# A change to a kernel

A Trainium2 kernel in raw Bass. Each change is traced through the code before it is run; then its result is given, and at the end why.

## The inputs

From the reference program:

~~~python
D_MODEL = 1024
BATCH = 1
SEQ = 128
DEPTH = 1
DEC_BATCH = 1
DEC_SEQ = 1024
PAST_LEN = 128
GRID_W = 64
HEAD_DIM = 64
ATTN_WIDTH = D_MODEL // 2
N_HEADS = ATTN_WIDTH // HEAD_DIM
N_KV_HEADS = max(N_HEADS // 4, 1)
Q_PER_KV = N_HEADS // N_KV_HEADS
KV_WIDTH = N_KV_HEADS * HEAD_DIM
CONV_WIDTH = D_MODEL - ATTN_WIDTH
CONV_K = 3
WINDOW = 128
BLOCK = 128
ROPE_BASE = 10000.0
AXIS_DIM = HEAD_DIM // 2
N_FREQ = AXIS_DIM // 2
N_GROUPS = 4
EXPERTS_PER_GROUP = 8
N_EXPERTS = N_GROUPS * EXPERTS_PER_GROUP
TOP_K = 2
D_EXPERT = D_MODEL // 4
IN_WIDTH = ATTN_WIDTH + 2 * KV_WIDTH + 3 * CONV_WIDTH
EPS = 1e-6
NEG = -1e30
SCALE = HEAD_DIM ** -0.5
kernel_name = "hybrid_swa_shortconv_hmoe_diffusion_step"
_drawn_inputs = setup_inputs
def setup_inputs(seed: int = 0) -> dict:
    key = jax.random.key(seed)
    ks = jax.random.split(key, 32)
    f32 = jnp.float32
    def nrm(k, shape, scale):
        return jax.random.normal(k, shape, f32) * scale
    L, D = DEPTH, D_MODEL
    return {
        "x_prompt": nrm(ks[0], (BATCH, SEQ, D), 1.0),
        "x_sample": nrm(ks[1], (DEC_BATCH, DEC_SEQ, D), 1.0),
        "cache_k": nrm(ks[2], (DEC_BATCH, DEPTH, PAST_LEN, N_KV_HEADS, HEAD_DIM), 1.0),
        "cache_v": nrm(ks[3], (DEC_BATCH, DEPTH, PAST_LEN, N_KV_HEADS, HEAD_DIM), 1.0),
        "c": nrm(ks[4], (DEC_BATCH, D), 1.0),
        "c_ctx": nrm(ks[5], (D,), 1.0),
        "w_mod": nrm(ks[6], (L, D, 6 * D), 0.5 * D ** -0.5),
        "b_mod": nrm(ks[7], (L, 6 * D), 0.02),
        "norm1_g": 1.0 + nrm(ks[8], (L, D), 0.02),
        "w_in": nrm(ks[9], (L, D, IN_WIDTH), D ** -0.5),
        "conv_w": nrm(ks[10], (L, CONV_K, CONV_WIDTH), CONV_K ** -0.5),
        "conv_b": nrm(ks[11], (L, CONV_WIDTH), 0.02),
        "sink": nrm(ks[12], (L, N_HEADS), 0.5),
        "attn_out_g": 1.0 + nrm(ks[13], (L, ATTN_WIDTH), 0.02),
        "conv_out_g": 1.0 + nrm(ks[14], (L, CONV_WIDTH), 0.02),
        "w_o": nrm(ks[15], (L, ATTN_WIDTH + CONV_WIDTH, D), (ATTN_WIDTH + CONV_WIDTH) ** -0.5),
        "norm2_g": 1.0 + nrm(ks[16], (L, D), 0.02),
        "w_coarse": nrm(ks[17], (L, D, N_GROUPS), D ** -0.5),
        "b_coarse": nrm(ks[18], (L, N_GROUPS), 0.01),
        "w_fine": nrm(ks[19], (L, D, N_EXPERTS), D ** -0.5),
        "b_fine": nrm(ks[20], (L, N_EXPERTS), 0.01),
        "w_gate": nrm(ks[21], (L, N_EXPERTS, D, D_EXPERT), D ** -0.5),
        "w_up": nrm(ks[22], (L, N_EXPERTS, D, D_EXPERT), D ** -0.5),
        "w_down": nrm(ks[23], (L, N_EXPERTS, D_EXPERT, D), D_EXPERT ** -0.5),
        "final_g": 1.0 + nrm(ks[24], (D,), 0.02),
    }
def setup_inputs(seed=0):
    import zlib
    import numpy as np
    out = dict(_drawn_inputs(seed))
    spreads = {}
    factors = {'norm1_g': 3.063,
     'conv_b': 8.0,
     'sink': 64.0,
     'attn_out_g': 8.0,
     'conv_out_g': 5.815,
     'norm2_g': 3.738,
     'b_coarse': 6.193,
     'b_fine': 8.0,
     'final_g': 8.106,
     'cache_k': 8.0,
     'cache_v': 8.0}
    for name, (base, spread) in spreads.items():
        noise = np.random.default_rng([zlib.crc32(name.encode()), seed]).standard_normal(out[name].shape)
        drawn = base * np.exp(spread * noise) if base else spread * noise
        out[name] = __import__('jax').numpy.asarray(drawn.astype(out[name].dtype))
    for name, factor in factors.items():
        out[name] = (out[name] * factor).astype(out[name].dtype)
    return out
~~~

## The kernel

This version passes the check below. Parts that the changes do not touch are left out, as marked.

~~~python
import concourse.bass as bass
from concourse import mybir
from contextlib import ExitStack
import numpy as np
P = 128
D = 1024
KD = D // P
N_LAT, N_CTX = 1024, 128
T = N_LAT + N_CTX
NT = T // P
NB = N_LAT // P
HD = 64
KV = 2
QG = 4
H = KV * QG
CG = 4
# ... lines 17 to 21 left out
IN_CHUNKS = 3 * CG + QG + 2
# ... lines 23 to 30 left out
def build(nc, a):
# ... lines 32 to 47 left out
    class Chain:
        def __init__(self, eng, name):
            self.eng, self.sem, self.count = eng, sem(name), 0
        def link(self, ins):
            ins.then_inc(self.sem, 1)
            self.count = self.count + 1
            self.eng.wait_ge(self.sem, self.count)
# ... lines 55 to 65 left out
    with root:
        sb = allocator(root)
        PS = root.enter_context(nc.psum_tensor("PS", [P, 8, 512], F32))
        ident = sb("ident", [P, P])
# ... lines 70 to 73 left out
        before = sb("before", [P, P])
# ... lines 75 to 85 left out
        cat = sb24("cat", [P, KD, T])
# ... lines 87 to 98 left out
        with ExitStack() as same:
            wmh = allocator(same)("wmh", [P, 2, 4 * T])
        h_hi = sb12("h_hi", [P, KD, T], F32R)
        with ExitStack() as same:
            xs = allocator(same)("xs", [P, NT, D])
        h_lo = sb12("h_lo", [P, KD, T], F32R)
# ... lines 105 to 135 left out
        s_wlo = sem("s_wlo")
        s_proj = sem("s_proj")
        s_xin = sem("s_xin")
        s_taken = sem("s_taken")
        s_wmb = sem("s_wmb")
        s_gemv2 = sem("s_gemv2")
        s_modp2 = sem("s_modp2")
        s_tap = sem("s_tap")
        s_y0 = sem("s_y0")
        s_ctx = sem("s_ctx")
        s_table = sem("s_table")
        s_raw = sem("s_raw")
        s_rot = sem("s_rot")
        s_rope = sem("s_rope")
        s_turned = sem("s_turned")
        s_nat = sem("s_nat")
# ... lines 152 to 156 left out
        kT = sb23("kT", [P, T])
        v_nat = sb23("v_nat", [P, NT, P])
        ckT = sb23("ckT", [P, P])
        cv = sb23("cv", [P, P])
        qT = cat[:, 0:QG, :]
        with ExitStack() as st:
# ... lines 163 to 170 left out
            work = [sb2(f"work{i}", [P, T]) for i in range(3)]
            rope_rot = sb2("rope_rot", [P, P])
# ... lines 173 to 177 left out
            wms = [wm] + [wmh[:, i, 0:KD * 512].rearrange("p (k n) -> p k n", k=KD)
                          for i in range(2)]
            def turned_rows(t):
                return PS[:, 2 * (t % 2):2 * (t % 2) + 2, :].rearrange("p a (k t) -> p (a k) t", k=4)
            cosT = wm[:, 0:2, :].rearrange("p a n -> p (a n)")
            sinT = wm[:, 2:4, :].rearrange("p a n -> p (a n)")
            xin_sb, u_sb, y_sb = work
            ck_raw = wm[:, 4, 0:P]
            nat = wm[:, 5, 0:P]
# ... lines 187 to 192 stand in the diff
            def groups(ap):
                return ap.rearrange("p (g n) -> p g n", g=TG)
            with nc.Block() as block:
                @block.sync
                def _(sp):
                    def first_slice(s):
                        if s == 3:
                            sp.wait_ge(s_gemv, 1)
                        sp.dma_start(wms[s % 3][:], a["w_mod"][s]).then_inc(s_wm[s % 3], 16)
                    def chunk(n):
                        if n >= 2:
                            sp.wait_ge(s_wlo, n - 1)
# ... lines 205 to 212 left out
                    def rows_in(part):
                        tiles_in = slice([0, 2, 5][part], [2, 5, 9][part])
                        sp.dma_start(xs[:, tiles_in, :], a["x_all"][:, tiles_in, :]
                                     ).then_inc(s_xload[part], 16)
                    sp.dma_start(craw[:], a["cvec"]).then_inc(s_cvec, 16)
                    rows_in(0)
                    sp.dma_start(ident[:], a["ident"]).then_inc(s_ident, 16)
# ... lines 220 to 233 left out
                    sp.dma_start(rope_rot[:], a["rope_rot"]).then_inc(s_ctx, 16)
                    sp.dma_start(cv[:], a["cache_v"]).then_inc(s_ctx, 16)
                    for n in range(2, IN_CHUNKS):
                        chunk(n)
                        if n - 1 < NEXTRA:
                            later_slice(n - 1)
                        if n == 12:
                            sp.wait_ge(s_gemv2, NEXTRA)
                            sp.dma_start(cosT, a["cos"]).then_inc(s_table, 16)
                            sp.dma_start(sinT, a["sin"]).then_inc(s_table, 16)
                            sp.dma_start(ck_raw, a["cache_k"]).then_inc(s_table, 16)
                    sp.wait_ge(s_nat, 5)
                    sp.dma_start(a["new_k"], nat[:, 0:P]).then_inc(s_kvout, 16)
                    sp.dma_start(a["new_v"], v_nat[:, NB, :]).then_inc(s_kvout, 16)
                    sp.wait_ge(s_ctx, 32)
                    sp.wait_ge(s_kvout, 32)
                @block.gpsimd
                def _(pool):
                    pool.wait_ge(s_modp2, NEXTRA)
# ... lines 253 to 261 left out
                    pool.tensor_tensor(fold[:, :, 0:2, :], fold[:, :, 0:2, :], fold[:, :, 2:4, :],
                                       ALU.add).then_inc(s_folding, 1)
                    pool.wait_ge(s_folding, 1)
                    pool.tensor_tensor(folded[:], fold[:, :, 0, :], fold[:, :, 1, :],
                                       ALU.add).then_inc(s_folding, 1)
                    pool.wait_ge(s_folding, 2)
                    gain = norm2_fold[64:96, :].unsqueeze(1).to_broadcast([32, 2, 32])
                    pool.tensor_tensor(fold[64:96, :, 2, :], folded[64:96, :, :], gain,
                                       ALU.mult).then_inc(s_folding, 1)
                    pool.wait_ge(s_folding, 3)
                    pool.tensor_tensor(folded[64:96, :, :], fold[64:96, :, 2, :], gain,
                                       ALU.add).then_inc(s_folding, 1)
# ... lines 274 to 283 left out
                def _(act):
# ... lines 285 to 306 left out
                    def h_high(k):
                        for c, tok in enumerate(KINDS):
# ... lines 309 to 323 left out
                    for half in range(2):
                        act.wait_ge(s_s1, 4 * half + 4)
                        for k in range(4 * half, 4 * half + 4):
                            h_high(k)
                    def take_xin(g):
                        act.wait_ge(s_proj, 3 * g + 1)
                        if g:
                            act.wait_ge(s_taken, 2 * g - 1)
                        act.activation(groups(xin_sb[:]), banks(3 * g % 2), ACT.Copy
                                       ).then_inc(s_xin, 1)
                    for n in range(2, NCONV):
# ... lines 335 to 340 left out
                        if n % 3 == 2:
                            act.wait_ge(s_taken, 2 * g + 1)
                            act.activation(y_sb[:], u_sb[:], ACT.Identity, bias=conv_b[:, g:g + 1],
                                           scale=conv_w[:, 3 * g + 1:3 * g + 2]).then_inc(s_y0, 1)
                    high(NCONV)
                    for n in range(NCONV, IN_CHUNKS + 1):
                        if n + 1 < IN_CHUNKS:
                            high(n + 1)
                        if n > NCONV:
# ... lines 350 to 360 stand in the diff
                def _(dve):
                    dve.memset(c_pad[:], 0.0).then_inc(s_fill, 1)
                    dve.memset(eps_col[:], EPS).then_inc(s_fill, 1)
                    dve.memset(ones[:], 1.0).then_inc(s_fill, 1)
                    dve.memset(modA[:], 0.0).then_inc(s_fill, 1)
                    dve.memset(mods[:], 0.0).then_inc(s_fill, 1)
                    def norm(t):
                        b = t % 2
                        dve.wait_ge(s_std, t + 1)
# ... lines 370 to 373 left out
                        dve.tensor_scalar(xn[b][:], xs[:, t, :], ssq[b][:, 0:1], None,
                                          ALU.mult).then_inc(s_xn, 1)
                    def low(n):
                        dve.wait_ge(s_whi, n + 1)
                        dve.tensor_tensor(w_lo[n % 2][:], w_raw[n % 2][:], raw(w_hi[n % 2][:]),
                                          ALU.subtract).then_inc(s_wlo, 1)
# ... lines 380 to 383 left out
                    def mod_row(s, bank):
                        dve.wait_ge(s_gemv, s + 1)
                        dve.tensor_tensor(modA[:, s * 512:s * 512 + 512], PS[:, bank, :],
                                          modA[:, s * 512:s * 512 + 512], ALU.add).then_inc(s_modp, 1)
                    def scales(half):
                        dve.wait_ge(s_mcol, 2 * half + 2)
                        mcol = PS[:, 6 + half, 0:32].rearrange("p (k c) -> p c k", c=2)
                        ks = slice(4 * half, 4 * half + 4)
                        for c in range(2):
                            dve.scalar_tensor_tensor(s1[:, c, ks], mcol[:, c, 8 + 4 * half:12 + 4 * half],
                                                     1.0, norm1_col[:, ks], ALU.add, ALU.mult
                                                     ).then_inc(s_s1, 1)
                            dve.tensor_copy(sh1[:, c, ks], mcol[:, c, ks]).then_inc(s_s1, 1)
                    def h_low(k):
                        h_now = work[1 + k % 2]
                        for c, tok in enumerate(KINDS):
                            dve.tensor_scalar(h_now[:, tok], cat[:, k, tok], s1[:, c, k:k + 1],
                                              sh1[:, c, k:k + 1], ALU.mult, ALU.add
# ... lines 402 to 416 left out
                    low(0)
# ... lines 418 to 424 left out
                    low(1)
# ... lines 426 to 433 left out
                    def keep_slice(m):
                        dve.wait_ge(s_gemv2, m + 1)
                        dst = mods[:, m * 512:m * 512 + 512]
                        dve.tensor_tensor(dst, PS[:, 6, :], dst, ALU.add).then_inc(s_modp2, 1)
                    for n in range(2, NCONV):
                        g = n // 3
                        if n % 3:
                            low(n)
                        if n - 2 < NEXTRA:
                            keep_slice(n - 2)
                        if n % 3 == 2:
                            dve.wait_ge(s_xin, g + 1)
                            dve.wait_ge(s_proj, n)
                            dve.tensor_tensor(groups(u_sb[:]), banks((n - 1) % 2),
                                              groups(xin_sb[:]), ALU.mult).then_inc(s_taken, 1)
                            dve.wait_ge(s_y0, g + 1)
                            w0, w2 = conv_w[:, 3 * g:3 * g + 1], conv_w[:, 3 * g + 2:3 * g + 3]
                            for m, (lo, hi, off, w) in enumerate([
                                    (1, N_LAT, -1, w0), (N_LAT + 1, T, -1, w0),
                                    (0, N_LAT - 1, 1, w2), (N_LAT, T - 1, 1, w2)]):
                                if m:
                                    dve.wait_ge(s_tap, 4 * g + m)
                                dve.scalar_tensor_tensor(
                                    y_sb[:, lo:hi], u_sb[:, lo + off:hi + off], w,
                                    y_sb[:, lo:hi], ALU.mult, ALU.add).then_inc(s_tap, 1)
                            low(n + 1)
                            dve.wait_ge(s_tap, 4 * g + 4)
                            dve.wait_ge(s_proj, n + 1)
                            dve.tensor_tensor(groups(cat[:, QG + g, :]), banks(n % 2),
# ... lines 463 to 498 stand in the diff
                        b = t % 2
                        pe.wait_ge(s_xn, t + 1)
                        if t >= 2:
                            pe.wait_ge(s_keptd if t % 2 else s_kept, t // 2)
                        cols = xn[b][:].rearrange("p (q k) -> p k q", k=KD)
                        for k in range(KD):
                            last = pe.transpose(PS[:, 2 * b + k // 4, (k % 4) * P:(k % 4 + 1) * P],
                                                cols[:, k, :], ident[:])
# ... lines 507 to 522 left out
                    def products(n, k):
                        b = n % 2
                        for g in range(TG):
                            o = PS[:, 3 * b + g, 0:TGN]
                            tok = slice(g * TGN, (g + 1) * TGN)
                            pe.matmul(o, w_hi[b][:, k, :], h_hi[:, k, tok],
                                      start=k == 0, stop=False)
                            pe.matmul(o, w_hi[b][:, k, :], h_lo[:, k, tok],
                                      start=False, stop=False)
                            last = pe.matmul(o, w_lo[b][:, k, :], h_hi[:, k, tok],
                                             start=False, stop=k == KD - 1)
                        if k == KD - 1:
                            last.then_inc(s_proj, 1)
                    def project(n):
                        pe.wait_ge(s_wlo, n + 1)
                        for k in range(KD):
                            products(n, k)
                    def slice_sum(m):
                        pe.wait_ge(s_wmb, 16 * (m + 1))
                        if m:
                            pe.wait_ge(s_modp2, m)
# ... lines 544 to 549 left out
                    for t in range(5):
                        turn(t)
                    pe.wait_ge(s_cpad, 1)
                    mod_sum(0, 4)
                    turn(5)
                    turn(6)
# ... lines 556 to 558 left out
                    turn(7)
                    turn(8)
# ... lines 561 to 564 left out
                    for k in range(KD):
                        pe.wait_ge(s_hlo, k + 1)
                        if k == 0:
                            pe.wait_ge(s_wlo, 1)
                        products(0, k)
                        if k == 0:
                            pe.wait_ge(s_wlo, 2)
                        if k < KD - 2:
                            products(1, k)
# ... lines 574 to 580 left out
                    for k in range(KD - 2, KD):
                        products(1, k)
                    slice_sum(0)
                    for n in range(2, NCONV):
                        g = n // 3
                        if n % 3 == 0:
                            pe.wait_ge(s_taken, 2 * g - 1)
                        if n % 3 == 1:
                            pe.wait_ge(s_taken, 2 * g)
                        if n % 3 == 2:
                            pe.wait_ge(s_xin, g + 1)
# ... lines 592 to 629 stand in the diff
        s_exp = sem("s_exp")
        s_inv = sem("s_inv")
        s_pT = sem("s_pT")
        s_pTs = [sem(f"s_pTs{v}") for v in range(KV)]
        s_pv = sem("s_pv")
        s_spread = sem("s_spread")
        s_spreadout = sem("s_spreadout")
        s_o = sem("s_o")
        s_wo = [sem(f"s_wo{i}") for i in range(2)]
# ... lines 639 to 647 left out
        with ExitStack() as st:
# ... lines 649 to 657 left out
            inv_row = sb3("inv_row", [P, QG * P])
            probs = [sb3(f"probs{i}", [P, 4 * P + 1]) for i in range(4)]
            pT = [sb3(f"pT{i}", [P, 4, KV, QG, P]) for i in range(2)]
            NBLK = NT
            NSTEP = NBLK * QG
# ... lines 663 to 666 left out
            def mask_of(b):
                first = 0 if 0 < b < NB else 4 * P
                return band[:, first:first + chunks_of(b) * P]
            with nc.Block() as block:
# ... lines 671 to 679 left out
                def _(pool):
                    for c in range(KD):
# ... lines 682 to 684 left out
                        pool.tensor_scalar(wo_g[:], wo_raw[c % 2][:], out_g[:, c:c + 1], 1.0,
                                           ALU.mult, ALU.mult).then_inc(s_wog, 1)
                        pool.wait_ge(s_wog, c + 1)
                        pool.tensor_scalar(wo_hi[:, c, :], wo_g[:], 1.0, 1.0, ALU.mult,
                                           ALU.mult).then_inc(s_wohi, 1)
# ... lines 690 to 693 left out
                def _(act):
                    def weigh(m, v):
                        b, slot, q = m // QG, 2 * (m % QG) + v, 2 * m + v
# ... lines 697 to 705 left out
                    def take(m):
                        b, j, n = m // QG, m % QG, chunks_of(m // QG)
# ... lines 708 to 717 left out
                    for s in range(NSTEP + 4):
# ... lines 719 to 723 left out
                        if s % QG == 3 and s >= QG:
                            take_inv(s // QG - 1)
                @block.vector
                def _(dve):
                    dve.wait_ge(s_sink, 32)
                    dve.tensor_scalar(neg_sink[:], neg_sink[:], -1.0, None, ALU.mult
# ... lines 730 to 734 left out
                    def negate(m, v):
                        b, slot, q = m // QG, 2 * (m % QG) + v, 2 * m + v
# ... lines 737 to 740 left out
                        dve.tensor_tensor_reduce(
                            out=scores[:, slot, 1:wide + 1], in0=PS[:, 2 * (m % 2) + v, 0:wide],
                            in1=mask_of(b), scale=-SCALE, scalar=neg_sink[:, slot:slot + 1],
                            op0=ALU.add, op1=ALU.min,
# ... lines 745 to 776 left out
                def _(pe):
# ... lines 778 to 792 left out
                    def turn(m, v):
# ... lines 794 to 802 left out
                    def values(b, c):
                        n = chunks_of(b)
                        if c == 0:
                            for v in range(KV):
                                pe.wait_ge(s_pTs[v], QG * (b + 1))
# ... lines 808 to 904 left out
        with ExitStack() as st:
# ... lines 906 to 996 left out
            def mix_gpsimd(pool):
                pool.memset(w_rt[:], 0.0).then_inc(s_clear4, 1)
                def fold_squares(t):
                    pool.wait_ge(s_csq, t + 1)
                    four = csq[:].rearrange("p (g c) n -> p g c n", g=2)
                    pool.tensor_tensor(four[:, :, 0:2, :], four[:, :, 0:2, :],
                                       four[:, :, 2:4, :], ALU.add).then_inc(s_folded, 1)
# ... lines 1004 to 1011 left out
                for n in range(3):
                    pool.indirect_dma_start(
                        out=xrows[:, n, :], out_offset=None, in_=h2_rows,
                        in_offset=bass.IndirectOffsetOnAxis(tabg[:, n:n + 1].bitcast(U32), 0),
                        bounds_check=T - 1, oob_is_err=False).then_inc(s_gx[n], 16)
# ... lines 1017 to 1105 left out
            def mix_vector(dve):
                chain.eng = dve
                link = chain.link
                def low(t):
                    dve.wait_ge(s_chi, t + 1)
                    if t >= 2:
                        dve.wait_ge(s_main, t - 1)
                    dve.tensor_tensor(cat_lo[t % 2][:], tile(cat, t), raw(cat_hi[t % 2][:]),
                                      ALU.subtract).then_inc(s_clo, 1)
# ... lines 1115 to 1119 left out
                def combine(t, c, n, conv, cols, ks):
# ... lines 1121 to 1123 left out
                    dve.scalar_tensor_tensor(conv[0], conv[1], grs[:, 1:2], conv[2],
                                             ALU.mult, ALU.add).then_inc(s_comb, 1)
# ... lines 1126 to 1131 left out
                    dve.tensor_tensor(tile(cat, t)[:, ks, :], chunks(mix[:, cols]),
                                      chunks(xt[t % 2][:, cols]), ALU.add).then_inc(s_x2, 1)
                def modulate(t, c, n, cols, ks):
                    dve.wait_ge(s_xr, t + 1)
                    dve.scalar_tensor_tensor(chunks(h2[t % 2][:, cols]), tile(cat, t)[:, ks, :],
                                             xss[:, 2:3], chunks(rows[:, c, 2, cols]),
                                             ALU.mult, ALU.mult).then_inc(s_h2a, 1)
                    dve.wait_ge(s_h2a, n + 1)
                    dve.tensor_tensor(h2[t % 2][:, cols], h2[t % 2][:, cols], rows[:, c, 1, cols],
                                      ALU.add).then_inc(s_h2, 1)
# ... lines 1142 to 1159 left out
                def logit(t, bank):
                    dve.wait_ge(s_route, t + 1)
                    dve.tensor_tensor(logits[:, t:t + 1, :], PS[:, bank:bank + 1, 0:NROUTE],
                                      b_rt[:].unsqueeze(1), ALU.add).then_inc(s_logit, 1)
# ... lines 1164 to 1175 left out
                def choose(b):
# ... lines 1177 to 1196 left out
                    dve.tensor_tensor(both[:, tiles, :], oh[:, 0, tiles, :], oh[:, 1, tiles, :],
                                      ALU.add).then_inc(s_both, 1)
# ... lines 1199 to 1243 left out
                def add_table(b):
# ... lines 1245 to 1248 left out
                    else:
                        dve.wait_ge(s_tabread, b)
                        dve.tensor_tensor(tabacc[:], PS[:, 7, TABLE:TABLE + 2 * NE], tabacc[:],
                                          ALU.add).then_inc(s_tabread, 1)
# ... lines 1253 to 1281 left out
                dve.tensor_scalar(xss[:, 4:5], xss[:, 0:1], 1.0 / D, float(EPS),
                                  ALU.mult, ALU.add).then_inc(s_bias, 1)
# ... lines 1284 to 1317 left out
            def mix_tensor(pe):
# ... lines 1319 to 1351 left out
                def turn(t):
# ... lines 1353 to 1435 left out
                placed(PS[:, 1, 0:NE], 3, slice(0, 1), first=False).then_inc(s_tabps, 1)
                pe.wait_ge(s_gate, 4)
                placed(PS[:, 2, 0:NE], 2, slice(1, 2), final=False)
                placed(PS[:, 2, 0:NE], 3, slice(1, 2), first=False).then_inc(s_gatesum, 1)
# ... lines 1440 to 1475 left out
        with ExitStack() as st:
# ... lines 1477 to 1512 left out
            with nc.Block() as block:
# ... lines 1514 to 1562 left out
                def _(pool):
                    mix_gpsimd(pool)
                    pool.wait_ge(s_tab, 4)
                    def gather(n):
                        if n >= 3:
                            pool.wait_ge(s_turnx, n - 2)
                        pool.indirect_dma_start(
                            out=xrows[:, n % 3, :], out_offset=None, in_=h2_rows,
                            in_offset=bass.IndirectOffsetOnAxis(tabg[:, n:n + 1].bitcast(U32), 0),
                            bounds_check=T - 1, oob_is_err=False).then_inc(s_gx[n % 3], 16)
# ... lines 1573 to 1589 left out
                    def one_round(r):
                        pool.wait_ge(s_tab, 4 * r + 8)
                        pool.sem_inc(s_pass, 1)
                        def one_expert(e, m):
# ... lines 1594 to 1597 left out
                            pool.indirect_dma_start(
                                out=xrows[:, 0, :], out_offset=None, in_=h2_rows,
                                in_offset=bass.IndirectOffsetOnAxis(oid[:, 0:1].bitcast(U32), 0),
                                bounds_check=T - 1, oob_is_err=False).then_inc(s_gx[0], 16)
# ... lines 1602 to 1688 left out
                def _(dve):
# ... lines 1690 to 1692 left out
                    link = chain.link
                    def low(n, h):
                        dve.wait_ge(s_hi, 2 * n + h + 1)
                        dve.tensor_tensor(gu_lo[:, n % 3, h, :], w_gu[:, n % 3, h, :],
                                          raw(gu_hi[n % 2][:, h, :]), ALU.subtract
                                          ).then_inc(s_lo, 1)
# ... lines 1699 to 1716 left out
                    def out(n):
                        dve.wait_ge(s_blend, n + 1)
                        dve.wait_ge(s_down, n + 1)
                        dve.tensor_tensor(halves(yrows[:, n % 2, :]), PS[:, 5:7, :],
                                          halves(yrows[:, n % 2, :]), ALU.mult).then_inc(s_y, 1)
# ... lines 1722 to 1725 left out
                    def read_table(done):
                        dve.wait_ge(s_tabps, done + 2)
                        dve.tensor_scalar(empty[:], PS[:, 7, 0:NE], 0.0, float(BIG), ALU.is_equal,
                                          ALU.mult).then_inc(s_empty, 1)
                        dve.wait_ge(s_empty, done)
                        dve.scalar_tensor_tensor(tab[:], PS[:, 7, 0:NE], -1.0, empty[:], ALU.add,
                                                 ALU.add).then_inc(s_tab, 1)
# ... lines 1733 to 1764 left out
                    def one_round(r):
# ... lines 1766 to 1772 left out
                        def one_expert(e, m):
# ... lines 1774 to 1796 left out
                            dve.tensor_tensor(halves(yrows[:, 0, :]), PS[:, 5:7, :],
                                              halves(yrows[:, 0, :]), ALU.mult).then_inc(s_y, 1)
# ... lines 1799 to 1802 left out
                    def combine(t):
                        x, first = yt[:, t, 0, :].rearrange("p (k n) -> p k n", k=KD), None
                        if t in DVE_SUMS:
                            dve.wait_ge(s_yt[t], 16)
                            dve.tensor_tensor(yt[:, t, 0, :], yt[:, t, 0, :], yt[:, t, 1, :],
                                              ALU.add).then_inc(s_dsum, 1)
                            dve.wait_ge(s_dsum, DVE_SUMS.index(t) + 1)
                            first = x
                        else:
                            dve.wait_ge(s_sum, PE_SUMS.index(t) + 1)
                            first = PS[:, 2 * (t % 4):2 * (t % 4) + 2, :].rearrange(
# ... lines 1814 to 1816 left out
                    def finish(t):
# ... lines 1818 to 1820 left out
                        dve.scalar_tensor_tensor(yt[:, t, 0, :], yt[:, t, 0, :], fss[:, t, 2:3],
                                                 fg[:], ALU.mult, ALU.mult).then_inc(s_fin, 1)
# ... lines 1823 to 1829 left out
                def _(pe):
# ... lines 1831 to 1843 left out
                    def products(o, hi, lo, x, h):
                        for k in range(4):
                            cols = slice(k * 2 * FE, (k + 1) * 2 * FE)
                            kk = 4 * h + k
                            pe.matmul(o, xT_hi[:, x, kk, :], hi[:, cols], start=kk == 0, stop=False)
                            pe.matmul(o, xT_hi[:, x, kk, :], lo[:, cols], start=False, stop=False)
                            last = pe.matmul(o, xT_lo[:, x, kk, :], hi[:, cols], start=False,
                                             stop=kk == KD - 1)
                        return last
                    def gate_up(n, h):
# ... lines 1854 to 1856 left out
                        elif h == 0 or n == 0:
# ... lines 1858 to 1860 left out
                        products(PS[:, n % 2, :], gu_hi[n % 2][:, h, :], gu_lo[:, n % 3, h, :],
                                 n % 2, h).then_inc(s_gu, 1)
                    def turn_a(n):
# ... lines 1864 to 1867 left out
                        for c in range(FC):
                            o = n % 2 * FE + c * P
                            last = pe.transpose(PS[:, 2, o:o + P], cols[:, c, :], ident[:])
                        last.then_inc(s_turna, 1)
                    def down(n):
# ... lines 1873 to 1876 left out
                        for half in range(2):
                            for c in range(FC):
                                cols = slice(c * D + half * 512, c * D + half * 512 + 512)
                                last = pe.matmul(PS[:, 5 + half, :], aT[:, n % 2, c, :],
# ... lines 1881 to 1904 left out
                    def one_round(r):
                        pe.wait_ge(s_match, 2 * r + PLACED + 2)
                        table()
                        def one_expert(e, m):
                            pe.wait_ge(s_gx[0], 16 * LAP + 16 * m + 16)
                            cols = xrows[:, 0, :].rearrange("p (q k) -> p k q", k=KD)
                            for k in range(KD):
                                last = pe.transpose(PS[:, 3 + k // 4, (k % 4) * P:(k % 4 + 1) * P],
                                                    cols[:, k, :], ident[:])
# ... lines 1914 to 1916 left out
                            for h in range(2):
                                last = products(PS[:, 0, :], gu_hi[0][:, h, :], gu_lo[:, 0, h, :],
# ... lines 1919 to 1922 left out
                            for c in range(FC):
                                last = pe.transpose(PS[:, 2, c * P:(c + 1) * P], acols[:, c, :],
                                                    ident[:])
# ... lines 1926 to 1928 left out
                            for half in range(2):
                                for c in range(FC):
                                    cols = slice(c * D + half * 512, c * D + half * 512 + 512)
                                    last = pe.matmul(PS[:, 5 + half, :], aT[:, 0, c, :],
# ... lines 1933 to 1940 left out
                    for t in PE_SUMS:
# ... lines 1942 to 1944 left out
                        for half in range(2):
                            for k in range(TOPK):
                                last = pe.matmul(PS[:, 2 * (t % 4) + half, :], ident[:],
                                                 yt[:, t, k, half * 512:half * 512 + 512],
# ... lines 1949 to 1952 left out
def kernel(**inputs):
    from concourse import bacc
    from concourse.bass_utils import run_bass_kernel_spmd
    x = {k: np.asarray(v) for k, v in inputs.items()}
    def cols(v, n=P):
        return v.reshape(-1, n).T
    pair = np.concatenate([np.r_[g * HD:(g + 1) * HD, (QG + g) * HD:(QG + g + 1) * HD]
                           for g in range(QG)])
    aw, kvw, cw = H * HD, KV * HD, CG * P
    conv0 = aw + 2 * kvw
# ... lines 1963 to 1969 stand in the diff
        return np.concatenate([head, v[:, 2 * D:]], axis=1)
    w_mod = by_chunk(x["w_mod"][0]).reshape(P, KD, MODS, 512).transpose(2, 0, 1, 3)
    w_o = x["w_o"][0][np.concatenate([pair, np.arange(aw, aw + cw)])].reshape(KD, P, D)
    percol = np.concatenate([
        x["norm1_g"][0].reshape(P, KD),
        x["conv_w"][0].reshape(3, CG, P).transpose(2, 1, 0).reshape(P, 3 * CG),
        cols(x["conv_b"][0]),
        cols(x["attn_out_g"][0][pair]), cols(x["conv_out_g"][0])], axis=1)
    f = np.float32
    freq = (f(10000.0) ** (-np.arange(16, dtype=f) / f(16))).astype(f)
    tok = np.arange(N_LAT)
    ang = np.stack([(tok // 64).astype(f)[:, None] * freq, (tok % 64).astype(f)[:, None] * freq])
    ang = np.concatenate([ang, ang], axis=2).transpose(0, 2, 1).reshape(HD, N_LAT)
    cos, sin = (np.tile(fn(ang).astype(f), (KV, 1)) for fn in (np.cos, np.sin))
    rot = np.zeros((P, P), f)
# ... lines 1985 to 1988 left out
    q, m = np.arange(P)[:, None], np.arange(P)[None, :]
    free, before, after = np.zeros((P, P)), np.where(m >= q, 0, NEG), np.where(m <= q, 0, NEG)
    band = np.concatenate([free, before, free, after, free, free, after], axis=1).astype(f)
    selcol = np.zeros((P, 2), f)
# ... lines 1993 to 1995 left out
    row_id = ((np.arange(NT)[None, None, :] * P + np.arange(P)[:, None, None]) * TOPK
              + np.arange(TOPK)[None, :, None] + 1).astype(f)
    slot_id = np.tile(np.arange(P, dtype=f), (P, 1))
    w_gu = np.concatenate([x["w_gate"][0].reshape(NE, P, KD, FE),
                           x["w_up"][0].reshape(NE, P, KD, FE)], axis=3)
    w_gu = w_gu.reshape(NE, P, 2, KD * FE).transpose(0, 2, 1, 3)
    erow = np.stack([np.arange(NE), np.arange(NE) // PER_GROUP]).astype(f)
    arrays = {
        "x_all": np.concatenate([x["x_sample"][0], x["x_prompt"][0]]).reshape(NT, P, D
                                                                              ).transpose(1, 0, 2),
        "cvec": np.stack([x["c"][0], x["c_ctx"]], axis=1).reshape(P, KD, 2),
        "w_mod": w_mod, "b_mod": np.repeat(by_chunk(x["b_mod"]), 2, axis=0), "w_in": w_in, "w_o": w_o,
        "percol": percol,
        "cache_k": x["cache_k"].reshape(P, P), "cache_v": x["cache_v"].reshape(P, P),
        "sink": x["sink"].reshape(KV, QG).T.reshape(1, H), "norm2_g": x["norm2_g"], "final_g": x["final_g"][None],
        "w_route": np.concatenate([x["w_coarse"][0], x["w_fine"][0]], 1).reshape(KD, P, NROUTE
                                                                              ).transpose(1, 0, 2),
        "b_route": np.concatenate([x["b_coarse"], x["b_fine"]], axis=1),
        "w_gu": w_gu,
        "w_down": x["w_down"][0].reshape(NE, P, FE // P * D),
        "ident": np.eye(P, dtype=f), "rope_rot": rot, "cos": cos, "sin": sin, "band": band,
# ... lines 2017 to 2019 left out
    outs = {"y_all": (T, D), "new_k": (P, P), "new_v": (P, P)}
    arrays = {f"in_{k}": np.ascontiguousarray(v) for k, v in arrays.items()}
# ... lines 2022 to 2029 left out
    return (y[N_LAT:][None], y[:N_LAT][None], got["new_k"].reshape(1, 1, N_CTX, KV, HD),
            got["new_v"].reshape(1, 1, N_CTX, KV, HD))
~~~

## The check

Each version is built for the chip and then run in the instruction-level simulator with its race detector on. The run must end, and the outputs must be finite and agree with the reference within bounds. A version can fail by a data race, a semaphore race, a deadlock, NaN or inf, wrong values, a read of memory that it has not written, or a refusal by the build. The simulator fills memory that was never written with NaN and refuses most reads of bytes that still belong to an earlier tile.

## Change 1, to the kernel above

~~~diff
--- before.py
+++ after.py
@@ -187,6 +187,7 @@
             XPART = [0, 0, 1, 1, 1, 2, 2, 2, 2]
             KINDS = [slice(0, N_LAT), slice(N_LAT, T)]
             NCONV = 3 * CG
+            V_PARTS = [4, 4, 1]
             NEXTRA = MODS - 4
             def banks(s):
                 return PS[:, 3 * s:3 * s + 3, 0:TGN]
@@ -350,11 +351,13 @@
                             act.wait_ge(s_proj, n)
                             if n == 13:
                                 act.wait_ge(s_taken, 8)
-                            elif n < 18:
-                                act.wait_ge(s_rope, n - 13)
+                            elif n == 14:
+                                act.wait_ge(s_rope, 1)
+                                act.wait_ge(s_turned, 1)
+                            elif n == 15:
+                                act.wait_ge(s_turned, 4)
                             else:
-                                act.wait_ge(s_rope, 5)
-                                act.wait_ge(s_turned, 1)
+                                act.wait_ge(s_rope, n - 14)
                             act.activation(groups(work[0][:]), banks((n - 1) % 2),
                                            ACT.Copy).then_inc(s_raw, 1)
                 @block.vector
@@ -463,36 +466,38 @@
                                               groups(y_sb[:]), ALU.mult).then_inc(s_taken, 1)
                     turn = chain
                     chain.eng = dve
-                    for n in range(NCONV, IN_CHUNKS):
-                        if n + 1 < IN_CHUNKS:
-                            low(n + 1)
-                        c = n - 13
-                        if 0 <= c < 5:
-                            if c == 0:
-                                dve.wait_ge(s_table, 48)
-                            dve.wait_ge(s_raw, c + 1)
-                            turn.link(dve.tensor_tensor(work[1][:, 0:N_LAT], work[0][:, 0:N_LAT],
-                                                        cosT, ALU.mult))
-                            dve.wait_ge(s_rot, c + 1)
-                            turn.link(dve.tensor_tensor(
-                                work[2][:, 0:N_LAT].rearrange("p (a n) -> p a n", a=2),
-                                PS[:, 6:8, :], sinT.rearrange("p (a n) -> p a n", a=2), ALU.mult))
-                            if c < QG:
-                                turn.link(dve.tensor_copy(qT[:, c, N_LAT:T], work[0][:, N_LAT:T]))
-                                dve.tensor_tensor(qT[:, c, 0:N_LAT], work[1][:, 0:N_LAT],
-                                                  work[2][:, 0:N_LAT], ALU.add).then_inc(s_rope, 1)
-                            else:
-                                turn.link(dve.tensor_copy(kT[:, N_LAT:T], work[0][:, N_LAT:T]))
-                                dve.tensor_tensor(kT[:, 0:N_LAT], work[1][:, 0:N_LAT],
-                                                  work[2][:, 0:N_LAT], ALU.add).then_inc(s_rope, 1)
+                    def rope(i, c, dst):
+                        dve.wait_ge(s_raw, c + 1)
+                        turn.link(dve.tensor_tensor(work[1][:, 0:N_LAT], work[0][:, 0:N_LAT],
+                                                    cosT, ALU.mult))
+                        dve.wait_ge(s_rot, i + 1)
+                        turn.link(dve.tensor_tensor(
+                            work[2][:, 0:N_LAT].rearrange("p (a n) -> p a n", a=2),
+                            PS[:, 6:8, :], sinT.rearrange("p (a n) -> p a n", a=2), ALU.mult))
+                        turn.link(dve.tensor_copy(dst[:, N_LAT:T], work[0][:, N_LAT:T]))
+                        dve.tensor_tensor(dst[:, 0:N_LAT], work[1][:, 0:N_LAT],
+                                          work[2][:, 0:N_LAT], ALU.add).then_inc(s_rope, 1)
+                    def turned_values(part):
+                        dve.wait_ge(s_turned, part + 2)
+                        first, nb = 4 * part, V_PARTS[part]
+                        src = PS[:, 7 - part % 2, 0:nb * P].rearrange("p (b n) -> p b n", n=P)
+                        dve.tensor_copy(v_nat[:, first:first + nb, :], src).then_inc(s_nat, 1)
+                    low(13)
+                    low(14)
+                    dve.wait_ge(s_table, 48)
+                    rope(0, 0, kT)
                     dve.wait_ge(s_turned, 1)
                     dve.tensor_copy(nat[:, 0:P], PS[:, 6, 0:P]).then_inc(s_nat, 1)
                     dve.tensor_copy(ckT[:], PS[:, 6, P:2 * P]).then_inc(s_nat, 1)
-                    for part, blocks in enumerate([range(0, 4), range(4, 8), range(8, 9)]):
-                        dve.wait_ge(s_turned, part + 2)
-                        first, nb = blocks[0], len(blocks)
-                        src = PS[:, 6 + (part + 1) % 2, 0:nb * P].rearrange("p (b n) -> p b n", n=P)
-                        dve.tensor_copy(v_nat[:, first:first + nb, :], src).then_inc(s_nat, 1)
+                    low(15)
+                    turned_values(0)
+                    turned_values(1)
+                    low(16)
+                    turned_values(2)
+                    rope(1, 2, qT[:, 0, :])
+                    low(17)
+                    for g in range(1, QG):
+                        rope(g + 1, g + 2, qT[:, g, :])
                 @block.tensor
                 def _(pe):
                     def turn(t):
@@ -592,38 +597,53 @@
                         project(n)
                         if n - 1 < NEXTRA:
                             slice_sum(n - 1)
-                    pe.wait_ge(s_ctx, 32)
-                    for n in range(NCONV, IN_CHUNKS + 1):
-                        if n < IN_CHUNKS:
-                            if n < 14:
-                                pe.wait_ge(s_taken, n - 5)
-                            else:
-                                pe.wait_ge(s_raw, n - 13)
-                            project(n)
-                        c = n - 13
-                        if 0 <= c < 5:
-                            pe.wait_ge(s_raw, c + 1)
-                            if c == 0:
-                                pe.wait_ge(s_modp2, NEXTRA)
-                            else:
-                                pe.wait_ge(s_rope, c)
-                            for half in range(2):
-                                last = pe.matmul(PS[:, 6 + half, :], rope_rot[:],
-                                                 work[0][:, half * 512:half * 512 + 512],
-                                                 start=True, stop=True)
-                            last.then_inc(s_rot, 1)
-                    pe.wait_ge(s_rope, 5)
-                    pe.wait_ge(s_table, 48)
-                    pe.transpose(PS[:, 6, 0:P], work[0][:, N_LAT:T], ident[:])
-                    pe.transpose(PS[:, 6, P:2 * P], ck_raw, ident[:]).then_inc(s_turned, 1)
-                    pe.wait_ge(s_raw, 6)
-                    for part, blocks in enumerate([range(0, 4), range(4, 8), range(8, 9)]):
-                        if part:
+                    def rotate(i, c):
+                        pe.wait_ge(s_raw, c + 1)
+                        pe.wait_ge(s_rope, i)
+                        if i == 1:
+                            pe.wait_ge(s_nat, 5)
+                        for half in range(2):
+                            last = pe.matmul(PS[:, 6 + half, :], rope_rot[:],
+                                             work[0][:, half * 512:half * 512 + 512],
+                                             start=True, stop=True)
+                        last.then_inc(s_rot, 1)
+                    def turn_keys():
+                        pe.wait_ge(s_rope, 1)
+                        pe.transpose(PS[:, 6, 0:P], work[0][:, N_LAT:T], ident[:])
+                        pe.transpose(PS[:, 6, P:2 * P], ck_raw, ident[:]).then_inc(s_turned, 1)
+                    def turn_values(part):
+                        if part == 0:
+                            pe.wait_ge(s_raw, 2)
+                        else:
                             pe.wait_ge(s_nat, part + 1)
-                        for m, t in enumerate(blocks):
-                            last = pe.transpose(PS[:, 6 + (part + 1) % 2, m * P:(m + 1) * P],
+                        for m in range(V_PARTS[part]):
+                            t = 4 * part + m
+                            last = pe.transpose(PS[:, 7 - part % 2, m * P:(m + 1) * P],
                                                 work[0][:, t * P:(t + 1) * P], ident[:])
                         last.then_inc(s_turned, 1)
+                    pe.wait_ge(s_ctx, 32)
+                    for n in range(NCONV, IN_CHUNKS):
+                        if n < 14:
+                            pe.wait_ge(s_taken, n - 5)
+                        else:
+                            pe.wait_ge(s_raw, n - 13)
+                        pe.wait_ge(s_wlo, n + 1)
+                        for k in range(KD):
+                            products(n, k)
+                            if n == 14 and k == 4:
+                                turn_keys()
+                            if n == 15 and k == 1:
+                                turn_values(2)
+                        if n == 13:
+                            pe.wait_ge(s_table, 48)
+                            pe.wait_ge(s_modp2, NEXTRA)
+                            rotate(0, 0)
+                        if n == 14:
+                            turn_values(0)
+                            turn_values(1)
+                        if n >= 15:
+                            rotate(n - 14, n - 13)
+                    rotate(4, 5)
         s_sink = sem("s_sink")
         s_score = sem("s_score")
         s_masked = sem("s_masked")
@@ -1963,7 +1983,7 @@
     order = [pair]
     conv_cols = [np.r_[conv0 + part * cw + g * P:conv0 + part * cw + (g + 1) * P]
                  for g in range(CG) for part in (2, 1, 0)]
-    order = np.concatenate([*conv_cols, pair, np.r_[aw:conv0]])
+    order = np.concatenate([*conv_cols, np.r_[aw:conv0], pair])
     w_in = x["w_in"][0][:, order].reshape(P, KD, IN_CHUNKS, P).transpose(2, 0, 1, 3)
     def by_chunk(v):
         head = v[:, 0:2 * D].reshape(-1, 2, P, 2, 4).transpose(0, 3, 1, 4, 2).reshape(-1, 2 * D)
~~~

### Trace

1. Hunks in order.
- Constants: `V_PARTS = [4, 4, 1]`, used by the vector and tensor queues.
- Scalar: the waits before each `work[0]` copy change for n = 14..18 (`s_rope`, `s_turned`).
- Vector: the loop over n is unrolled. `rope(i, c, dst)` and `turned_values(part)` touch work[0..2], kT, qT, v_nat and banks 6 and 7. `low(13..17)` is placed by hand.
- Tensor: `rotate`, `turn_keys` and `turn_values` are interleaved with `products`, including inside the accumulation of chunks 14 and 15. They write banks 6 and 7.
- Host: the column order becomes conv, then `np.r_[aw:conv0]`, then `pair`.

2. Chunk mapping. IN_CHUNKS = 12 + 4 + 2 = 18 and NCONV = 12. `aw:conv0` is 256 columns, so chunk 12 is K, chunk 13 is V, and chunks 14..17 are the four q pairs. Scalar trip n copies `banks((n - 1) % 2)`, which is chunk n-1, and makes `s_raw` n-12. So raw 1 = K, raw 2 = V, raw 3..6 = q0..q3. `rope(0, 0, kT)` waits raw 1, `rope(1, 2, qT[:, 0, :])` waits raw 3, and `rope(4, 5, qT[:, 3, :])` waits raw 6. Data and destinations match.

3. Does the scalar queue overwrite `work[0]` too early? At n=14, V replaces K. K's readers are the rotation, the cosine product, the context copy and the key transpose. `s_rope` 1 comes after the vector readers, since each `turn.link` waits for its own instruction. It also follows rot 1. `s_turned` 1 covers the transpose. At n=15, q0 replaces V, whose only readers are nine transposes. `s_turned` 4 is on the last of them, and the Trainium skill's TensorE page says matmuls start and complete in program order. At n=16, 17 and 18 the waits are rope 2, 3 and 4, where rope 2 is q0, the content being replaced. At n=13, `s_taken` 8 frees xin. Closed.

4. First tensor trips. n=12: taken 7, wlo 13, products give proj 13. n=13: taken 8, wlo 14, proj 14. Then table 48, modp2 NEXTRA, and `rotate(0, 0)` waits raw 1 and rope 0, a threshold already met, then rot 1. Can the vector queue supply this? It does low(13), giving wlo 14, then low(14), then table 48 and rope 0. low(14) needs whi 15 from `high(14)`, issued in scalar trip 13 ahead of the raw 1 copy. The interior of `high` is left out; at worst a wait there for proj 13 (chunk 12 done) is met before this point. The table loads hang only on chunk 12's load and `s_gemv2`, neither behind this code. No cycle here.

5. Tensor n=14: raw 1, wlo 15, products k=0..4, then `turn_keys` waits rope 1. The vector queue reaches rope 1 from raw 1 and rot 1, both already produced. turned 1 follows, then k=5..7 and proj 15. The scalar queue in trip 14 issues high(15), then waits proj 14, rope 1 and turned 1, and gives raw 2. `turn_values(0)` needs raw 2. `turn_values(1)` needs nat 2, which the vector queue gives right after turned 1. turned reaches 3.

6. Tensor n=15: raw 2, wlo 16, products k=0,1, then `turn_values(2)` waits nat 3. The vector order is nat 1, nat 2, low(15) = wlo 16, `turned_values(0)` on turned 2 = nat 3, `turned_values(1)` on turned 3 = nat 4, low(16), `turned_values(2)`. low(15) needs whi 16 from scalar trip 14, before that trip's waits. low(16) needs whi 17 from trip 15, whose high(16) comes before its turned 4 wait. A possible proj 15 there is met after chunk 14. turned 4 comes without low(16), so no loop closes. Then nat 5, proj 16, raw 3 (proj 15, turned 4), and `rotate(1, 2)` with raw 3, rope 1, nat 5.

7. Last trips. n=16: raw 3, wlo 17 from low(16), proj 17. `rotate(2, 3)` needs raw 4, which scalar trip 16 gives on proj 16 and rope 2. The vector queue completes rope(1) on rot 2 before low(17), while high(17) is issued in trip 16 before the rope 2 wait. n=17: raw 4, wlo 18, then `rotate(3, 4)` with raw 5 and rope 3. Finally `rotate(4, 5)`: raw 6 needs proj 18 and rope 4, rope(3) being complete. Final counts are rope 5, turned 4, nat 5, raw 6. The sync queue's loads need wlo n-1: chunk 17 needs wlo 16, given by low(15). Deadlock is not found.

8. Banks 6 and 7. rotate(0) writes both; `s_modp2` NEXTRA covers `keep_slice` in bank 6. Bank 7's earlier `scales` read precedes that on the vector queue. turn_keys writes bank 6 after rope 1, whose linked sine product read both banks. V part 0 goes to bank 7, part 1 to bank 6 after nat 2, part 2 to bank 7 after nat 3. The vector source `7 - part % 2` gives 7, 6, 7, the same. While tensor writes 7, vector may read 6, and the reverse; the PSUM page makes different banks free of collision. rotate(1) waits nat 5, so both banks have been read. Later rotates wait for the preceding rope. Closed.

9. Do the transposes inside open accumulations damage them? Chunk 14 accumulates in banks 0..2 and chunk 15 in 3..5. The transposes land in 6 and 7, and the PSUM page limits a start's clearing to its own bank. Chunk 14 starts after raw 1 drained banks 0..2; chunk 15 after raw 2 drained 3..5; chunks 16 and 17 after raw 3 and 4. Closed.

10. w_lo reuse with the moved `low` calls. low(15) writes w_lo[1] after turned 1, past products(13). low(16) writes w_lo[0] after turned 3, past products(14). low(17) writes w_lo[1] after rot 2, past products(15). low(13) and low(14) keep their old order and their `s_whi` gates. Reuse is ordered.

11. Vector temporaries. Could a next rope overwrite work[1] or work[2] under the preceding unlinked add? rope(1) waits raw 3, behind raw 2, which waited rope 1. rope(2..4) wait raw 4..6, each behind rope 2..4. Ordered. For rope(0), raw 1 is behind taken 8, the last y_sb read. All three products and copies are linked before the final add reads them.

12. Outputs. `nat` and `ck_raw` lie in wm slots 5 and 4, outside the tables in 0..3. Vector writes nat after table 48, behind `s_gemv2` NEXTRA. The key transpose reads untouched K context columns. The sync queue waits nat 5, so both nat and `v_nat[:, NB, :]`, written by `turned_values(2)` with first = 8 and nb = 1, are complete. V block columns 8*128..1152 equal T exactly. Incrementing engines of `s_nat`, `s_turned`, `s_rope` and `s_raw` stay single, so thresholds are unambiguous.

13. Legality. `qT[:, 0, :]` is [P, T] with dim 0 the partitions; `dst` slices have the shapes used before. No new tensor is allocated. The addresses behind `sb23` are left out, so an overlap of kT, now written earlier, cannot be formed from printed lines; its lifetime name spans the stage.

14. Weighing. No fault is found in order, counts, banks or column mapping. The riskiest new access is the copy of q0 over V in scalar trip 15, closed by `act.wait_ge(s_turned, 4)`. Next is rotate(1) over banks 6 and 7, closed by `pe.wait_ge(s_nat, 5)`. Residual doubt is in the hidden body of `high` and the placement of kT and v_nat. The forecast is a pass.

Verdict before the run: it passes the check (chance of passing: 88 in 100).

### Result

The version passed the check. It also gave the right result on a Trainium2 chip.

## Why change 1 passed

A near version failed with a data race:

~~~text
PsumBankConflict: PSUM bank conflict (core 0): PE WRITE(PS) and the earlier DVE READ(PS) both use PSUM bank 6, partitions 0-31, and nothing orders them: the earlier instruction is DVE instruction #119 and engine PE is only synchronized with DVE instructions through #118.
Prior Instruction I-564 : DVE TensorCopy wait:S[s_turned]>=3 out=[dt.float32@v_nat_set+512:[[1152, 128], [1, 512]]] in=[dt.float32@PS_set+3072:[[4096, 128], [1, 512]]]  update:S[s_nat]++1
[cut]
~~~

From that version to this one:

~~~diff
--- before.py
+++ after.py
@@ -601,4 +601,6 @@
                         pe.wait_ge(s_raw, c + 1)
                         pe.wait_ge(s_rope, i)
+                        if i == 1:
+                            pe.wait_ge(s_nat, 5)
                         for half in range(2):
                             last = pe.matmul(PS[:, 6 + half, :], rope_rot[:],
~~~

Rotation is the next to reuse PSUM banks 6 and 7 after the value transposes. In `rotate(1, 2)` the other waits are `s_raw` 3 and `s_rope` 1. Raw 3 stands behind `act.wait_ge(s_turned, 4)`, which proves that the tensor engine wrote the transposes, not that the vector engine has read parts 1 and 2. The tensor engine's own wait in `turn_values(2)` is `s_nat` 3, the copy of part 0. Nothing there covers the vector reads of part 1 (bank 6, `s_nat` 4) and part 2 (bank 7, `s_nat` 5). The next `low` that would imply nat 4, `low(16)`, is awaited only for chunk 16, after this rotation. `pe.wait_ge(s_nat, 5)` orders both reads.

Without that line the message names the `v_nat_set+512` copy waiting `s_turned` 3. Its source offset 3072 is 6 × 512, bank 6, so it is `turned_values(1)`. "Only synchronized ... through #118" fits nat 3, so #118 is likely `turned_values(0)`. The PE write is likely the half 0 matmul of `rotate(1, 2)`. The bank 7 read of part 2 would be equally unordered, though the message does not show it.

The deciding rule, from the message and the PSUM page, is that two engines need an order on one bank and quadrant. The version with the wait also gave the right result on the chip; the near version there is not run.

The trace in hindsight. Step 8 decided it: "rotate(1) waits nat 5, so both banks have been read", and step 14 ranks that wait second among the risks. Step 3 closes the overwrite of V in `work[0]`, a separate hazard that `s_turned` 4 handles. The trace did not show that raw 3 and rope 1 alone leave the reads of nat 4 and nat 5 open. Steps 4 and 6 rested on the left-out body of `high`, and step 13 guessed kT's placement from its name; the pass settles these doubts for the simulator, and the right result on the chip speaks for that run.

To carry over. When transposes or matmuls on another path start sharing PSUM banks with a rotation, check that the writer waits for the consumer's last read of each bank, since a semaphore showing that the writes finished says nothing about those reads.
